# A change to a kernel

A Trainium2 kernel in raw Bass. Each change is traced through the code before it is run; then its result is given, and at the end why.

## The inputs

From the reference program:

~~~python
D_MODEL = 1024
BATCH = 1
SEQ = 1024
DEPTH = 2
DEC_BATCH = 8
DEC_SEQ = 8
PAST_LEN = 512
PAGE_SIZE = 128
N_META = 16
N_EVEN = (DEPTH + 1) // 2
N_ODD = DEPTH // 2
CONV_A_CH = D_MODEL // 2
CONV_A_WIDTH = 31
N_HEADS_B = 8
HEAD_DIM_B = (D_MODEL // 2) // N_HEADS_B
ATT_B_CH = N_HEADS_B * HEAD_DIM_B
Q_BLOCK = 128
FORGET_BIAS_INIT = 3.0
SCONV_CH = D_MODEL // 2
SCONV_WIDTH = 3
POOL_CH = D_MODEL // 2
POOL_WINDOWS = (2, 4, 8, 16)
N_POOL_GROUPS = len(POOL_WINDOWS)
POOL_GROUP_CH = POOL_CH // N_POOL_GROUPS
POOL_HIST = max(POOL_WINDOWS) - 1
D_FF = ((8 * D_MODEL // 3 + 255) // 256) * 256
EVEN_IN = 2 * CONV_A_CH + 3 * ATT_B_CH + N_HEADS_B
EVEN_MIX = CONV_A_CH + ATT_B_CH
ODD_IN = 3 * SCONV_CH + POOL_CH
ODD_MIX = SCONV_CH + POOL_CH
DEEPNORM_ALPHA = float((2 * DEPTH) ** 0.25)
DEEPNORM_BETA = float((8 * DEPTH) ** -0.25)
LN_EPS = 1e-5
kernel_name = "hybrid_conformer_fox_shortconv_pool_step"
~~~

The reference program's inputs, by name, type and shape:

~~~text
x_prompt: float32 [1, 1024, 1024]
x_sample: float32 [8, 8, 1024]
cache_k: float32 [40, 1, 128, 8, 64]
cache_v: float32 [40, 1, 128, 8, 64]
cache_logf: float32 [40, 1, 128, 8]
page_table: int32 [8, 4]
state_conv_a: float32 [8, 1, 30, 512]
state_sconv: float32 [8, 1, 2, 512]
state_pool: float32 [8, 1, 15, 512]
meta_tokens: float32 [16, 1024]
w_in_even: float32 [1, 1024, 2568]
b_forget: float32 [1, 8]
w_dw_a: float32 [1, 31, 512]
b_dw_a: float32 [1, 512]
ln_a_g: float32 [1, 512]
ln_a_b: float32 [1, 512]
w_out_even: float32 [1, 1024, 1024]
w_in_odd: float32 [1, 1024, 2048]
w_sconv: float32 [1, 3, 512]
w_pool_mix: float32 [1, 4, 128, 128]
pool_scale: float32 [1, 512]
w_out_odd: float32 [1, 1024, 1024]
ln_mix_g: float32 [2, 1024]
ln_mix_b: float32 [2, 1024]
w_ffn_gate: float32 [2, 1024, 2816]
w_ffn_up: float32 [2, 1024, 2816]
w_ffn_down: float32 [2, 2816, 1024]
ln_ffn_g: float32 [2, 1024]
ln_ffn_b: float32 [2, 1024]
~~~

## The kernel

This version passes the check below. Parts that the changes do not touch are left out, as marked.

~~~python
from contextlib import ExitStack
import numpy as np
import concourse.bass as bass
from concourse import mybir
F32 = mybir.dt.float32
F32R = mybir.dt.float32r
I32 = mybir.dt.int32
ALU = mybir.AluOpType
ACT = mybir.ActivationFunctionType
AX_X = mybir.AxisListType.X
P = 128
D = 1024
KT = D // P
META, SEQ = 16, 1024
TP = META + SEQ
NS, NQ = 8, 8
T = TP + NS * NQ
NC = 3
C = T // NC
HALF = D // 2
HT = HALF // P
NH, HD = 8, 64
CW, SW, PW = 31, 3, 16
HA, HS, HP = CW - 1, SW - 1, PW - 1
# ... lines 25 to 32 left out
NTT = (T + P - 1) // P
EA, ES, EP = HA + TP + NS * (HA + NQ), HS + TP + NS * (HS + NQ), HP + TP + NS * (HP + NQ)
R_DW, R_BDW, R_LAG, R_LAB, R_SC, R_PS = 0, 31, 32, 33, 34, 37
R_MG, R_MB, R_FG, R_FB, R_ALL = 38, 42, 46, 50, 54
# ... lines 37 to 48 left out
TU_X, TU_PAR, TU_SA, TU_A, TU_KV, TU_LF, TU_LFS, TU_ST, TU_Y = 0, 18, 19, 21, 23, 41, 42, 43, 45
# ... lines 50 to 74 left out
def build(nc, t):
    ctx = ExitStack()
    with ctx:
# ... lines 78 to 81 left out
        def sem(name):
            return ctx.enter_context(nc.semaphore(name))
        CST, o = at("CST", 16512, [P, K_SEL])
        PRT, o = at("PRT", o, [P, HT, R_ALL])
# ... lines 86 to 91 left out
        AH, o = at("AH", A0, [P, KT, T], F32R)
        AL, B0 = at("AL", o, [P, KT, T], F32R)
        R0 = B0 + 12 * T * 4
        QKV, _ = at("QKV", B0, [P, 12, T])
        AEXT, o = at("AEXT", R0, [P, HT, EA])
        CACC, _ = at("CACC", o, [P, T])
        STA, o = at("STA", B0 + 11 * T * 4, [HA, HALF])
        STB, _ = at("STB", o, [NS * NQ, HALF])
        S, o = at("S", R0 + 26400, [P, 2, C])
        HF, _ = at("HF", o, [P, 2, C])
        ACMP, _ = at("ACMP", o, [P, HT, NS, NQ])
        SELC, _ = at("SELC", o, [P, NS, NH, NQ])
# ... lines 104 to 107 left out
        HH, o = at("HH", B0, [P, 2, T], F32R)
        HL, o = at("HL", o, [P, 2, T], F32R)
        Y, o = at("Y", o, [P, KT, T])
# ... lines 111 to 114 left out
        YCA, o = at("YCA", B0 + 8 * T * 4, [P, HT, C])
# ... lines 116 to 121 left out
        PIN, o = at("PIN", o, [R_ALL, HALF])
        SIN, o = at("SIN", o, [P, 2, HALF])
        STG, o = at("STG", A0, [P, 4, HALF])
        LFZ, o = at("LFZ", o, [NH, 3, T])
        LFC, o = at("LFC", o, [NH, TP])
        LCH, o = at("LCH", o, [NH, TP], F32R)
        LCL, o = at("LCL", o, [NH, TP], F32R)
        LFO, o = at("LFO", o, [P, NTT, NH])
# ... lines 130 to 135 left out
        VP, o = at("VP", o, [P, 2, NTT, P])
        PT, o = at("PT", o, [P, 2, NTT, P])
        KS2, o = at("KS2", o, [96, 2, TP], F32R)
        QBA, o = at("QBA", o, [32, TP])
# ... lines 140 to 155 left out
        MIX, o = at("MIX", B0, [P, HT, ES + T + EP])
        YEXT, BG, PEXT = MIX[:, :, 0:ES], MIX[:, :, ES:ES + T], MIX[:, :, ES + T:]
        assert (ES + T + EP) * 4 <= 4 * T * 4
        T1, o = at("T1", o, [P, EP + 1])
        T2, o = at("T2", o, [P, EP + 1])
        DH, o = at("DH", o, [P, T], F32R)
        WMR, _ = at("WMR", o, [P, HT, P])
        DL, o = at("DL", o, [P, T], F32R)
# ... lines 164 to 170 left out
        YO, _ = at("YO", A0, [P, 4, D])
        PS = ctx.enter_context(nc.psum_tensor("PS", [P, 8, 512], F32))
        XT = nc.dram_tensor("x_spill", [P, KT, T], F32, kind="Internal").ap()
        LFD = nc.dram_tensor("lf_spill", [NS * NH, NQ], F32, kind="Internal").ap()
# ... lines 175 to 181 left out
        def history(tile, h, k, s0, n):
            v = tile[:, k, h + TP:h + TP + NS * (h + NQ)].rearrange("p (s e) -> p s e", s=NS)
            return v[:, s0:s0 + n, 0:h]
        def by_seq(ap):
            return ap.rearrange("p (s e) -> p s e", s=NS)
        def row(k, r):
            return PRT[:, k % HT, r + k // HT:r + k // HT + 1]
# ... lines 189 to 191 left out
        w_hi, w_lo = sem("w_hi"), sem("w_lo")
        t_done, t_free = sem("t_done"), sem("t_free")
        x_hi, x0_ready, xt_copy = sem("x_hi"), sem("x0_ready"), sem("xt_copy")
        xt_sent = [sem("xt_sent0"), sem("xt_sent1")]
        gu_done, s_ready, gu_free = sem("gu_done"), sem("s_ready"), sem("gu_free")
        hh_ready, h_ready = sem("hh_ready"), sem("h_ready")
        d_done, d_free = sem("d_done"), sem("d_free")
        acmp_ready, sta_sent, acc_step, acc_done, conv_done = (sem("acmp_ready"), sem("sta_sent"), sem("acc_step"),
# ... lines 200 to 207 stand in the diff
        qk_done, nm_ready, exp_done, rc_ready, pn_ready = (sem("qk_done"), sem("nm_ready"), sem("exp_done"),
                                                           sem("rc_ready"), sem("pn_ready"))
        ta_done, tb_done, pta_ready, ptb_ready = sem("ta_done"), sem("tb_done"), sem("pta_ready"), sem("ptb_ready")
        pv_done, att_evac = sem("pv_done"), sem("att_evac")
        lfr_in, lfs_page, lfs_in, sel_in, cs_ready, cq_ready, sel_ready = (
            sem("lfr_in"), sem("lfs_page"), sem("lfs_in"), sem("sel_in"), sem("cs_ready"), sem("cq_ready"), sem("sel_ready"))
        kr_in, vr_in = [sem("kr_in0"), sem("kr_in1")], [sem("vr_in0"), sem("vr_in1")]
# ... lines 215 to 221 left out
        m_ready, y_in = sem("m_ready"), [sem(f"y_in{i}") for i in range(KT)]
        ln_part, ln_sum, ln_mean, ln_cen, ln_sq, ln_sum2, ln_var, ln_sd, ln_rs, ln_nrm = (
            sem("ln_part"), sem("ln_sum"), sem("ln_mean"), sem("ln_cen"), sem("ln_sq"), sem("ln_sum2"), sem("ln_var"),
            sem("ln_sd"), sem("ln_rs"), sem("ln_nrm"))
        ln_xf, ln_hi, x_ready, xt_spill = sem("ln_xf"), sem("ln_hi"), sem("x_ready"), sem("xt_spill")
        od_in, od_zero, wm_in, wm_hi, wm_lo, od_t = (sem("od_in"), sem("od_zero"), sem("wm_in"), sem("wm_hi"),
                                                     sem("wm_lo"), sem("od_t"))
# ... lines 229 to 235 stand in the diff
        w_out = [t[n][0].rearrange("(k p) n -> p k n", p=P) for n in ("w_out_even", "w_out_odd")]
        w_g = [t["w_ffn_gate"][i].rearrange("(k p) n -> p k n", p=P) for i in range(2)]
        w_u = [t["w_ffn_up"][i].rearrange("(k p) n -> p k n", p=P) for i in range(2)]
        w_d = [t["w_ffn_down"][i] for i in range(2)]
        def raw_cols(pos):
            return RAW[:, pos, :].rearrange("p (k m) -> p k m", k=KT)
        def token_pieces(i):
            lo, hi = i * P, min((i + 1) * P, T)
            spans = [(0, META, "meta_tokens"), (META, TP, "x_prompt"), (TP, T, "x_sample")]
# ... lines 245 to 248 left out
        xin_count = [16 * sum(len(token_pieces(j)) for j in range(i % 3, i + 1, 3)) for i in range(NTT)]
        tw = [min(P, T - i * P) for i in range(NTT)]
# ... lines 251 to 253 left out
        def att_units():
            na = nb = 0
            for a in range(36):
                i = ORDER[(a // 9) % 2][a % 9]
                groups = (i + 4) // 4
                yield a, (a // 9) % 2, a // 18, i, (P if i < 8 else META), min(P * (i + 1), TP), na, nb
# ... lines 260 to 274 left out
        def _(sp):
            def load(n, pos, src):
                sp.wait_ge(w_lo, n - 3)
                sp.dma_start(raw_cols(pos) if len(src.shape) == 3 else RAW[:, pos, :], src).then_inc(w_loaded[pos], 16)
            def cols(w, m):
                return w[:, :, bass.ds(m * P, P)]
            sp.dma_start(CST[:], t["consts"][:, 0:K_SEL]).then_inc(s_cst, 16)
            for i in range(NTT):
                if i >= 3:
# ... lines 284 to 291 stand in the diff
            with sp.Fori(0, 3) as it:
                for n in range(4):
                    load(2 * ST_QKV + 4 * it + n, n, cols(w_ug, 4 * it + n + 2 * HT))
            for n in range(4):
                load(2 * ST_OUT0 + n, (2 * ST_OUT0 + n) % 4, w_out[0][:, :, n * P:(n + 1) * P])
            kv = [t[n][0, 0].rearrange("t h d -> t (h d)") for n in ("k_prompt", "v_prompt")]
            kvs = [t[n].rearrange("s a q h d -> (s a q) (h d)") for n in ("k_sample", "v_sample")]
            for i in range(NTT):
                for j in range(2):
                    u = 2 * i + j
                    sp.wait_ge(t_free, 4 + TU_KV + u + 1)
                    if i < 8:
                        sp.dma_start(kv[j][i * P:(i + 1) * P, :], STG[:, u % 4, :]).then_inc(stg_sent[u % 4], 16)
                    else:
                        sp.dma_start(kv[j][i * P:TP, :], STG[0:META, u % 4, :]).then_inc(stg_sent[u % 4], 16)
                        sp.dma_start(kvs[j], STG[META:META + NS * NQ, u % 4, :]).then_inc(stg_sent[u % 4], 16)
# ... lines 308 to 310 left out
            with sp.Fori(0, 2) as it:
                sp.wait_ge(pv_done, 1 + 36 * it)
                for j in range(2):
                    c = bass.ds((2 * it + j) * P, P)
                    sp.dma_start(VP[:, j, 0:8, :], vd[0:8 * P].rearrange("(b p) n -> p b n", p=P)[:, :, c]).then_inc(vp_ready[j], 16)
                    sp.dma_start(VP[0:META, j, 8, :], vd[8 * P:TP, c]).then_inc(vp_ready[j], 16)
# ... lines 317 to 333 left out
            with sp.Fori(0, NS // 2 - 1) as it:
# ... lines 335 to 340 left out
            def ffn_weights(f):
# ... lines 342 to 348 left out
                with sp.Fori(0, NG // 2) as it:
# ... lines 350 to 368 left out
        def _(gp):
# ... lines 370 to 375 left out
            for i in range(2):
                gp.dma_start(SIN[0:4 * HA, i, :], sca[4 * HA * i:4 * HA * (i + 1), :]).then_inc(s_sin, 16)
# ... lines 378 to 381 left out
            gp.memset(AEXT[:, :, 0:HA], 0.0).then_inc(ext_zero, 1)
            gp.dma_start(t["conv_a_sample"][:, 0, 0:HA - NQ, :], t["state_conv_a"][:, 0, NQ:HA, :]).then_inc(pool_out, 16)
            gp.dma_start(t["pool_sample"][:, 0, 0:HP - NQ, :], t["state_pool"][:, 0, NQ:HP, :]).then_inc(pool_out, 16)
            for i in range(NTT):
# ... lines 386 to 388 left out
            with gp.Fori(0, NS) as s:
# ... lines 390 to 393 left out
            gp.wait_ge(gu_free, 2 + GU_QKV)
            for k in range(HT):
                gp.tensor_copy(ACMP[:, k, :, :], sample_cols(AEXT, HA, k)).then_inc(acmp_ready, 1)
            gp.wait_ge(t_free, 4 + TU_A + 1)
            gp.dma_start(t["conv_a_prompt"][0, 0], STA[:]).then_inc(sta_sent, 16)
            gp.wait_ge(t_free, 4 + TU_A + 2)
            for s in range(NS):
                gp.dma_start(t["conv_a_sample"][s, 0, HA - NQ:HA, :], STB[s * NQ:(s + 1) * NQ, :]).then_inc(sta_sent, 16)
            k, acc, tmp, steps = HT - 1, HF[:].rearrange("p b n -> p (b n)"), S[:].rearrange("p b n -> p (b n)"), [0]
            def pool_op(ins):
                steps[0] += 1
                ins.then_inc(pool_step, 1)
                gp.wait_ge(pool_step, steps[0])
            for lo, hi in ((0, TP // 2), (TP // 2, TP)):
                m = hi - lo
                pieces = [(acc[:, 0:m], tmp[:, 0:m], lambda j: prompt_cols(AEXT, HA, k, lo, hi, HA - j))]
                if hi == TP:
                    pieces.append((by_seq(acc[:, m:m + NS * NQ]), by_seq(tmp[:, m:m + NS * NQ]), lambda j: sample_cols(AEXT, HA, k, HA - j)))
                for j in range(CW):
                    for out, part, src in pieces:
                        if j == 0:
                            pool_op(gp.tensor_scalar(out, src(j), row(k, R_DW), row(k, R_BDW), ALU.mult, ALU.add))
                        else:
                            pool_op(gp.tensor_scalar(part, src(j), row(k, R_DW + j), 1.0, ALU.mult, ALU.mult))
# ... lines 418 to 441 stand in the diff
            with gp.Fori(0, 2) as it:
                for a, h2, j, i, m, n, _, _ in ATT:
                    gp.wait_ge(rc_ready, 36 * it + a + 1)
                    gp.nop(nofuse=True)
                    gp.tensor_scalar(PB[0:m, a % 3, 0:n], PB[0:m, a % 3, 0:n], ST4[0:m, 2, a:a + 1], 1.0,
                                     ALU.mult, ALU.mult).then_inc(pn_ready, 1)
            gp.wait_ge(att_evac, 1 + 72)
            gp.dma_start(SELC[:].rearrange("p s h q -> p (s h q)"), t["consts"][:, K_SEL:K_ALL]).then_inc(sel_in, 16)
            gp.dma_start(LFS[:, PAST:KS], LFD).then_inc(lfs_in, 16)
# ... lines 451 to 462 left out
            with gp.Fori(0, NC) as it:
                cc = bass.ds(it * C, C)
                gp.wait_ge(la_var, it + 1)
                gp.tensor_tensor(YSA[:], AEXT[:, 0:2, cc], AEXT[:, 2:4, cc], ALU.add).then_inc(la_sum, 1)
# ... lines 467 to 525 left out
            def store_y(c):
                n = sum(len(YPIECES[x]) for x in range(c))
                for a, w in YPIECES[c]:
                    gp.wait_ge(t_free, 4 + TU_Y + 2 * (n + 1))
                    dst = t["y_prompt"][0, a - META:a - META + w, :] if a < TP else t["y_sample"].rearrange("s q d -> (s q) d")
# ... lines 531 to 537 left out
        def _(pe):
# ... lines 539 to 541 left out
            def mm3(out, wh, wl, xh, xl, first, last):
                pe.matmul(out, wh, xh, start=first, stop=False)
                pe.matmul(out, wh, xl, start=False, stop=False)
                return pe.matmul(out, wl, xh, start=False, stop=last)
            def transposes(u, bank, pieces):
                pe.wait_ge(t_free, u + 1)
                for out, src, idn in pieces:
                    m = pe.transpose(out, src, idn)
                m.then_inc(t_done, 1)
            def gu_stage(stage, pos, unit, par, before=None):
                pe.wait_ge(w_lo, 2 * stage + 2)
                for c in range(NC):
                    if before:
                        before(c)
                    pe.wait_ge(gu_free, unit + c + 1)
                    for w in range(2):
                        out = PS[:, 2 * ((par + c) % 2) + w, 0:C]
                        for k in range(KT):
                            ks = slice(k * P, (k + 1) * P)
                            m = mm3(out, WHI[:, pos + w, ks], WLO[:, pos + w, ks], AH[:, k, chunk(c)], AL[:, k, chunk(c)],
                                    k == 0, k == KT - 1)
                    m.then_inc(gu_done, 1)
# ... lines 564 to 577 left out
            def gu_unit(pos, unit, par, c):
                pe.wait_ge(gu_free, unit + 1)
                for w in range(2):
                    for k in range(KT):
                        ks = slice(k * P, (k + 1) * P)
                        m = mm3(PS[:, 2 * par + w, 0:C], WHI[:, pos + w, ks], WLO[:, pos + w, ks], AH[:, k, chunk(c)], AL[:, k, chunk(c)],
                                k == 0, k == KT - 1)
                m.then_inc(gu_done, 1)
            def gu_stage(stage, pos, unit, par, before=None):
                pe.wait_ge(w_lo, 2 * stage + 2)
                for c in range(NC):
                    if before:
                        before(c)
                    gu_unit(pos, unit + c, (par + c) % 2, c)
            def head(ln, st, unit):
# ... lines 593 to 595 left out
                for c in range(NC):
                    pe.wait_ge(x_ready, 12 * ln + 4 * (c + 1))
                    for j in range(2):
                        pe.wait_ge(w_lo, 2 * (st + j) + 2)
                        gu_unit(2 * (st + j) % 4, unit + 2 * c + j, j, c)
                        if j == 0 and c == 0:
                            mean(ln, 2)
# ... lines 603 to 614 stand in the diff
                                      for j in range(HT)])
            pe.wait_ge(s_sin, 32)
            for i in range(2):
# ... lines 618 to 628 stand in the diff
            pe.wait_ge(acmp_ready, HT)
            u = TU_A + 1
            transposes(u, 4 + u % 4, [(PS[0:NS * NQ, 4 + u % 4, k * P:(k + 1) * P], ACMP[:, k, :, :].rearrange("p s e -> p (s e)"), IDN)
                                      for k in range(HT)])
            with pe.Fori(0, 3) as it:
                for j in range(2):
                    gu_stage(ST_QKV + 2 * it + j, 2 * j, GU_QKV + 6 * it + 3 * j, 3 * j)
            pe.wait_ge(wf_lo, 1)
            pe.wait_ge(t_free, 4 + TU_KV)
            for c in range(NC):
                for k in range(KT):
                    m = mm3(PS[0:NH, 4 + c, 0:C], WFH[:, k, :], WFL[:, k, :], AH[:, k, chunk(c)], AL[:, k, chunk(c)], k == 0, k == KT - 1)
                m.then_inc(f_done, 1)
            pe.wait_ge(gu_free, 2 + GU_FF0)
            pe.wait_ge(f_act, NC)
            for i in range(NTT):
# ... lines 645 to 649 left out
            u = TU_LF
            transposes(u, 4 + u % 4, [(PS[0:tw[i], 4 + u % 4, NH * i:NH * (i + 1)], LFZ[:, 2, i * P:i * P + tw[i]], IDN[0:NH, 0:NH])
                                      for i in range(NTT)])
            pe.wait_ge(t_free, 4 + TU_LF + 1)
            pe.wait_ge(idr_ready, 2)
            def scores(it, a, h2, j, i, m, n, na, nb):
# ... lines 656 to 662 left out
                for b in range((n + 511) // 512):
# ... lines 664 to 670 left out
                    mm = pe.matmul(out, QS2[:, h2, ms], KS2[:, h2, lo:hi], start=False, stop=True)
# ... lines 672 to 698 left out
            with pe.Fori(0, 2) as it:
# ... lines 700 to 710 left out
            pe.wait_ge(t_free, 4 + TU_LFS + 1)
            pe.wait_ge(qbd_zero, 2)
            def turn_keys(s, j, loads):
                pe.wait_ge(kr_in[j], 64 * loads)
# ... lines 715 to 732 left out
            def sample_values(s, j, loads):
# ... lines 734 to 741 left out
                pe.wait_ge(vr_in[j], 80 * loads)
# ... lines 743 to 755 left out
            with pe.Fori(0, NC) as it:
# ... lines 757 to 760 left out
            def out_product(layer, st, dn):
                for q in range(4):
                    pos = 2 * (st + q) % 4
                    pe.wait_ge(w_lo, 2 * (st + q) + 2)
# ... lines 765 to 776 left out
            def ffn(f):
# ... lines 778 to 780 left out
                def down(g, par, last=False):
                    pos = 2 * (st + 3 * par + 2) % 4
                    pe.wait_ge(w_lo, 2 * (st + 3 * g) + 6)
                    for c in range(NC):
                        if last and c == 2:
# ... lines 786 to 795 left out
                def group(g, par, last=False):
                    for j in range(2):
                        gu_stage(st + 3 * g + j, 2 * (st + 3 * par + j) % 4, gu + 6 * g + 3 * j, 3 * j)
                    down(g, par, last)
                head(2 * f, st, gu)
                down(0, 0)
                with pe.Fori(0, NG // 2 - 1) as it:
# ... lines 803 to 805 left out
                group(NG - 1, 0, last=True)
            out_product(0, ST_OUT0, DN_OUT0)
            ffn(0)
            def mix(i):
                pe.wait_ge(gu_free, 2 + GU_ODD + 6 * (i + 1))
# ... lines 811 to 820 left out
            for i in range(HT):
                if i:
                    gu_stage(ST_ODD + 2 * i, 2 * ST_ODD % 4, GU_ODD + 6 * i, 0)
# ... lines 824 to 833 left out
                if i:
                    gu_stage(ST_ODD + 2 * i + 1, (2 * ST_ODD + 2) % 4, GU_ODD + 6 * i + 3, 1)
                if i == 0:
                    pe.wait_ge(wm_lo, 1)
                    pe.wait_ge(t_free, 4 + TU_ST + 2)
# ... lines 839 to 844 left out
            pe.wait_ge(gu_free, 2 + GU_FF1 + 6 * NG)
# ... lines 846 to 861 left out
        def _(act):
# ... lines 863 to 870 left out
            def split(stage, pos, it2=None):
                for j in range(2):
                    n = 2 * stage + j
                    act.wait_ge(w_loaded[pos + j], 16 * it2 if it2 is not None else 16 * (n // 4 + 1))
                    act.copy(WHI[:, pos + j, :], RAW[:, pos + j, :]).then_inc(w_hi, 1)
            def loads(stage_base, it):
                return stage_base // 2 + it + 1
            def x_tile(i):
                for h in range(2):
                    u = 2 * i + h
                    act.wait_ge(t_done, u + 1)
                    src = PS[:, 4 + u % 4, :].rearrange("p (k n) -> p k n", k=4)[:, :, 0:tw[i]]
                    act.copy(AH[:, 4 * h:4 * h + 4, i * P:i * P + tw[i]], src).then_inc(x_hi, 1)
# ... lines 884 to 902 stand in the diff
            act.wait_ge(xt_sent[1], 16 * 4)
            act.wait_ge(t_free, 4 + TU_A)
            for it in range(3):
                for j in range(2):
                    st = ST_QKV + 2 * it + j
                    split(st + 1, 2 * (1 - j))
                    for c in range(NC):
                        gated(GU_QKV + 6 * it + 3 * j + c, (3 * j + c) % 2, ACT.Copy, S, QKV[:, 4 * it + 2 * j, chunk(c)])
            act.wait_ge(f_done, NC)
            act.wait_ge(s_bf, 16)
            for c in range(NC):
                act.activation(LFZ[:, 0, chunk(c)], PS[0:NH, 4 + c, 0:C], ACT.Identity, bias=BF[:, 0:1]).then_inc(f_act, 1)
            act.wait_ge(f_act, NC)
            act.activation(LFZ[:, 1, :], LFZ[:, 0, :], ACT.Abs).then_inc(f_act, 1)
            act.wait_ge(f_act, NC + 1)
            act.activation(LFZ[:, 1, :], LFZ[:, 1, :], ACT.Exp, scale=-1.0).then_inc(f_act, 1)
            act.wait_ge(f_act, NC + 2)
# ... lines 920 to 925 stand in the diff
            def expo(it, a, h2, j, i, m, n, na, nb):
                base = (0, 3)[a % 2]
                act.wait_ge(nm_ready, 36 * it + a + 1)
                src = PS[0:m, base:base + (n + 511) // 512, :].rearrange("p b n -> p (b n)")[:, 0:n]
                act.activation(PB[0:m, a % 3, 0:n], src, ACT.Exp, bias=ST4[0:m, 0, a:a + 1],
                               accum_out=ST4[0:m, 1, a:a + 1]).then_inc(exp_done, 1)
# ... lines 932 to 951 left out
            with act.Fori(0, 2) as it:
# ... lines 953 to 999 left out
            with act.Fori(0, NC) as it:
# ... lines 1001 to 1010 left out
                for k in range(HT):
                    act.activation(AEXT[:, k, cc], YCA[:, k, :], ACT.Silu, bias=row(k, R_LAB), scale=row(k, R_LAG)).then_inc(la_act, 1)
# ... lines 1013 to 1017 left out
            for c in range(NC):
                for q in range(4):
                    src = AEXT if q < 2 else QKV
# ... lines 1021 to 1032 left out
            def finish(ln, c):
                k, layer, cc = 3 * ln + c, ln // 2, chunk(c)
                g, b = ((R_MG, R_MB), (R_FG, R_FB))[ln % 2]
                for q in range(5):
                    if q < 4:
                        act.wait_ge(ln_nrm, 4 * k + q + 1)
                        for o in (2 * q, 2 * q + 1):
                            last = act.activation(Y[:, o, cc], Y[:, o, cc], ACT.Identity, bias=row(o, b + 2 * layer), scale=row(o, g + 2 * layer))
                        last.then_inc(ln_xf, 1)
# ... lines 1042 to 1062 left out
            def out_product(st, dn):
                for q in range(4):
                    if q:
                        act.wait_ge(d_done, dn + 6 * q)
                    split(st + q + 1, 2 * (st + q + 1) % 4)
            def hidden(g, f, gu, j, c, u=None):
                u = 3 * j + c if u is None else u
                v, par = 66 * f + 6 * g + u, u % 2
                gated(gu + 6 * g + u, par, ACT.Silu, S)
                act.wait_ge(gu_free, 2 + gu + 6 * g + u + 1)
                act.copy(HH[:, j, chunk(c)], HF[:, par, :]).then_inc(hh_ready, 1)
            def ffn(f):
                st, gu, dn = ffn_units(f)
                def split_next():
                    act.wait_ge(d_done, dn)
                    split(st + 1, 2 * (st + 1) % 4)
                head(2 * f, split_next, lambda j, c: hidden(0, f, gu, j, c, 2 * c + j), lambda: split(st + 2, 2 * (st + 2) % 4))
                split(st + 3, 2 * (st + 3) % 4)
                def group(it, par, last=False):
                    g = 2 * it + (1 if par else 2)
                    for j in range(3):
# ... lines 1084 to 1086 left out
                        for e in range(0 if last and j == 2 else 2):
# ... lines 1088 to 1092 left out
                with act.Fori(0, NG // 2 - 1) as it:
# ... lines 1094 to 1096 left out
                group(NG // 2 - 1, 0, last=f == 1)
# ... lines 1098 to 1103 left out
            def odd_unit(i, n, j, c):
                if j == 0:
                    gated(GU_ODD + 6 * i + n, n % 2, ACT.Copy, S)
                else:
                    gated(GU_ODD + 6 * i + n, n % 2, ACT.Copy, S, BG[:, i, chunk(c)])
            def odd_next():
                act.wait_ge(d_done, DN_OUT1)
                split(ST_ODD + 1, (2 * ST_ODD + 2) % 4)
            head(1, odd_next, lambda j, c: odd_unit(0, 2 * c + j, j, c), lambda: split(ST_ODD + 2, 2 * ST_ODD % 4))
            act.wait_ge(xt_spill, 48)
            for i in range(HT):
                for j in range(2 if i else 0):
                    split(ST_ODD + 2 * i + j + 1, 2 * (ST_ODD + j + 1) % 4)
# ... lines 1117 to 1124 left out
                act.copy(DH[:], DF[i][:, 0:T]).then_inc(dh_ready, 1)
# ... lines 1126 to 1130 left out
            act.wait_ge(oc_done, HT)
# ... lines 1132 to 1147 left out
        def _(dve):
            dve.sem_inc(t_free, 4)
            dve.sem_inc(gu_free, 2)
# ... lines 1151 to 1159 left out
            def split_slot(n, pos, j):
                dve.wait_ge(w_hi, n + j + 1)
                low(WLO[:, pos + j, :], RAW[:, pos + j, :], WHI[:, pos + j, :]).then_inc(w_lo, 1)
            def split(n, pos):
                for j in range(2):
                    split_slot(n, pos, j)
            def split_stage(s):
                split(2 * s, 2 * s % 4)
            def x_tile(i):
                for h in range(2):
                    u, cols = 2 * i + h, slice(i * P, i * P + tw[i])
# ... lines 1171 to 1191 stand in the diff
                if (c + 1) * C > TP:
                    last = op(sample_cols(tile, h, k), slice(TP - lo, C), True)
                return last
            def product(par, s_tile):
                def op(out, cols, seq):
                    a, b = PS[:, 2 * par + 1, cols], s_tile[:, par, cols]
                    return dve.tensor_tensor(out, by_seq(a) if seq else a, by_seq(b) if seq else b, ALU.mult)
                return op
            def plain(par):
                def op(out, cols, seq):
# ... lines 1202 to 1211 stand in the diff
                    for j in range(CW):
                        if steps:
                            dve.wait_ge(acc_step, steps)
                        acc_p, acc_s = CACC[:, 0:TP], by_seq(CACC[:, TP:T])
                        in_p, in_s = prompt_cols(AEXT, HA, k, 0, TP, HA - j), sample_cols(AEXT, HA, k, HA - j)
                        if j == 0:
                            for acc, src in ((acc_p, in_p), (acc_s, in_s)):
# ... lines 1219 to 1221 left out
                            for acc, src in ((acc_p, in_p), (acc_s, in_s)):
                                dve.scalar_tensor_tensor(acc, src, row(k, R_DW + j), acc, ALU.mult, ALU.add).then_inc(acc_step, 1)
                            steps += 2
                        else:
                            dve.scalar_tensor_tensor(acc_p, in_p, row(k, R_DW + j), acc_p, ALU.mult, ALU.add)
                            dve.scalar_tensor_tensor(acc_s, in_s, row(k, R_DW + j), acc_s, ALU.mult, ALU.add).then_inc(acc_done, 1)
                            dve.wait_ge(acc_done, k + 1)
# ... lines 1229 to 1241 stand in the diff
            for u, tile, rows in ((TU_A, STA, HA), (TU_A + 1, STB, NS * NQ)):
                dve.wait_ge(t_done, u + 1)
                dve.tensor_copy(tile[:], PS[0:rows, 4 + u % 4, :]).then_inc(t_free, 1)
            for q in range(6):
                split_stage(ST_QKV + q + 1)
                if q == 5:
                    dve.wait_ge(sta_sent, 16 * (1 + NS))
                for c in range(NC):
                    n = 3 * q + c
                    dve.wait_ge(s_ready, GU_QKV + n + 1)
                    dve.tensor_copy(QKV[:, 2 * q + 1, chunk(c)], PS[:, 2 * (n % 2) + 1, 0:C]).then_inc(gu_free, 1)
                    for _ in range(TAPS):
# ... lines 1254 to 1259 stand in the diff
            dve.tensor_tensor_scan(LFC[:], CST[0:NH, K_ONE:K_ONE + 1].to_broadcast([NH, TP]), LFZ[:, 2, 0:TP], 0.0,
                                   ALU.mult, ALU.add).then_inc(c_ready, 1)
            dve.wait_ge(c_hi, 1)
            low(LCL[:], LFC[:], LCH[:]).then_inc(c_lo, 1)
            for n in range(2 * NTT):
                u = TU_KV + n
                dve.wait_ge(t_done, u + 1)
# ... lines 1267 to 1269 left out
                dve.tensor_copy(STG[0:rows, n % 4, :], PS[0:rows, 4 + u % 4, :]).then_inc(t_free, 1)
            u = TU_LF
            dve.wait_ge(t_done, u + 1)
            dve.tensor_copy(LFO[:, 0:8, :], PS[:, 4 + u % 4, 0:8 * NH].rearrange("p (b h) -> p b h", b=8))
            dve.tensor_copy(LFO[0:tw[8], 8, :], PS[0:tw[8], 4 + u % 4, 8 * NH:9 * NH]).then_inc(t_free, 1)
# ... lines 1275 to 1282 left out
            def turned(it, a, h2, j, i, m, n, na, nb):
# ... lines 1284 to 1287 left out
                if i == 8:
                    dve.wait_ge(ta_done, NA * it + na + 2)
                    dve.tensor_copy(PT[0:META, a % 2, 8, 0:m], PS[0:META, 5, 0:m]).then_inc(pta_ready, 1)
            dve.wait_ge(ab_open, 1)
            def head_low(it, x, part):
                h2 = x % 2
                own, other = slice(HD * h2, HD * (h2 + 1)), slice(HD * (1 - h2), HD * (2 - h2))
                if part == 0:
                    dve.wait_ge(qk_hi, 16 * it + 4 * x + 1)
                    src = QKV[own, bass.ds(2 * it + x // 2 + HT, 1), 0:TP].rearrange("p a n -> p (a n)")
                    low(KS2[0:HD, h2, :], src, KS1[own, h2, :]).then_inc(qk_lo, 1)
# ... lines 1299 to 1302 left out
                else:
                    dve.tensor_scalar(QS2[64:96, h2, :], QBA[:], CST[0:32, bass.ds(K_MSK + 4 * it + x, 1)], None, ALU.mult).then_inc(qk_lo, 1)
            with dve.Fori(0, 2) as it:
# ... lines 1306 to 1316 left out
            dve.wait_ge(t_done, TU_LFS + 1)
            dve.tensor_copy(LFS[:, 0:PAST], PS[0:64, 6, :]).then_inc(t_free, 1)
            dve.wait_ge(t_free, 4 + TU_LFS + 1)
# ... lines 1320 to 1334 left out
            with dve.Fori(0, NC) as it:
                softmax(2 * it, 0)
                dve.wait_ge(la_mean, it + 1)
                for q in range(2):
                    qs = slice(2 * q, 2 * q + 2)
                    dve.tensor_tensor(YCA[:, qs, :], AEXT[:, qs, bass.ds(it * C, C)], two(PS[:, 7, 0:C]), ALU.subtract).then_inc(la_cen, 1)
# ... lines 1341 to 1349 left out
            for c in range(NC):
                for q in range(4):
                    src, qs = AEXT if q < 2 else QKV, slice(2 * q, 2 * q + 2)
# ... lines 1353 to 1392 left out
            def out_product(layer, st, dn):
                for q in range(4):
                    split_stage(st + q + 1)
# ... lines 1396 to 1405 left out
            def hidden(g, f, gu, j, c, u=None):
                u = 3 * j + c if u is None else u
                unit, v, par = gu + 6 * g + u, 66 * f + 6 * g + u, u % 2
                dve.wait_ge(s_ready, unit + 1)
                dve.tensor_tensor(HF[:, par, :], S[:, par, :], PS[:, 2 * par + 1, 0:C], ALU.mult).then_inc(gu_free, 1)
                dve.wait_ge(hh_ready, v + 1)
                low(HL[:, j, chunk(c)], HF[:, par, :], HH[:, j, chunk(c)]).then_inc(h_ready, 1)
            def down(g, f, dn, split_slot, first=False, last=False):
                for c in range(NC):
                    for o in range(KT):
                        n = 8 * c + o
                        if last and c == 2 and o % 2 == 0:
# ... lines 1418 to 1426 left out
            def ffn(f):
                st, gu, dn = ffn_units(f)
                head(2 * f, lambda: split_stage(st + 1), lambda j, c: hidden(0, f, gu, j, c, 2 * c + j), lambda: split_stage(st + 2))
                down(0, f, dn, lambda j: split_slot(2 * (st + 3), 2 * (st + 3) % 4, j), first=True)
                def group(it, par, last=False):
                    g = 2 * it + (1 if par else 2)
                    s0 = st + (3 if par else 6)
                    for j in range(2):
                        split(2 * (s0 + j + 1) + 12 * it, 2 * (s0 + j + 1) % 4)
                        for c in range(NC):
                            hidden(g, f, gu, j, c)
                    down(g, f, dn, lambda j: None if last and f == 1 else split_slot(2 * (s0 + 3) + 12 * it, 2 * (s0 + 3) % 4, j), last=last)
                with dve.Fori(0, NG // 2 - 1) as it:
# ... lines 1440 to 1442 left out
                group(NG // 2 - 1, 0, last=True)
# ... lines 1444 to 1457 left out
            def odd_unit(i, n, j, c):
                dve.wait_ge(s_ready, GU_ODD + 6 * i + n + 1)
                if j == 0:
                    to_ext(YEXT, HS, i, c, product(n % 2, S)).then_inc(gu_free, 1)
                else:
                    to_ext(PEXT, HP, i, c, plain(n % 2)).then_inc(gu_free, 1)
            head(1, lambda: split_stage(ST_ODD + 1), lambda j, c: odd_unit(0, 2 * c + j, j, c), lambda: split_stage(ST_ODD + 2))
            dve.wait_ge(xt_spill, 48)
            for u, bank, tile, h in ((TU_ST, 7, YEXT, HS), (TU_ST + 1, 4, PEXT, HP)):
                dve.wait_ge(t_done, u + 1)
                for k in range(HT):
                    last = dve.tensor_copy(history(tile, h, k, 0, NS), by_seq(PS[:, bank, NS * h * k:NS * h * (k + 1)]))
                last.then_inc(t_free, 1)
            dve.wait_ge(od_zero, 2)
            for i in range(HT):
                for j in range(2 if i else 0):
                    split_stage(ST_ODD + 2 * i + j + 1)
                    for c in range(NC):
                        odd_unit(i, 3 * j + c, j, c)
                if i == 0:
                    dve.wait_ge(wm_hi, 1)
                    low(WML[:], WMR[:], WMH[:]).then_inc(wm_lo, 1)
                    dve.wait_ge(t_free, 4 + TU_ST + 2)
                if i:
                    dve.wait_ge(ot_done, i)
                dve.wait_ge(gu_free, 2 + GU_ODD + 6 * (i + 1))
                y_new, p_new = sample_cols(YEXT, HS, i), sample_cols(PEXT, HP, i)
                dve.tensor_copy(by_seq(CMP[:, 0:NS * HS]), y_new[:, :, NQ - HS:])
                dve.tensor_copy(by_seq(CMP[:, NS * HS:]), p_new).then_inc(cmp_ready, 1)
# ... lines 1487 to 1489 left out
                for j in range(SW):
                    for acc, src in ((T1[:, 0:TP], prompt_cols(YEXT, HS, i, 0, TP, HS - j)),
                                     (by_seq(T1[:, TP:T]), sample_cols(YEXT, HS, i, HS - j))):
# ... lines 1493 to 1496 left out
                dve.tensor_tensor(BG[:, i, :], BG[:, i, :], T1[:, 0:T], ALU.mult).then_inc(oc_done, 1)
# ... lines 1498 to 1508 left out
                dve.scalar_tensor_tensor(by_seq(df[:, TP:T]), sums, 1.0 / w, p_new, ALU.mult, ALU.subtract).then_inc(df_ready, 1)
# ... lines 1510 to 1512 left out
                low(DL[:], df[:, 0:T], DH[:]).then_inc(dl_ready, 1)
# ... lines 1514 to 1522 left out
            def y_rows(c):
                n = sum(len(YPIECES[x]) for x in range(c))
                for a, w in YPIECES[c]:
                    for h in range(2):
                        u = 2 * n + h
                        dve.wait_ge(t_done, TU_Y + u + 1)
                        if n >= 4:
                            dve.wait_ge(yo_sent[n % 4], 16 * (n // 4))
                        dve.tensor_copy(YO[0:w, n % 4, h * HALF:(h + 1) * HALF], PS[0:w, u % 4, :]).then_inc(t_free, 1)
# ... lines 1532 to 1544 left out
_OUTS = [("y_prompt", (1, SEQ, D)), ("y_sample", (NS, NQ, D)), ("k_prompt", (1, 1, TP, NH, HD)), ("v_prompt", (1, 1, TP, NH, HD)),
         ("logf_prompt", (1, 1, TP, NH)), ("conv_a_prompt", (1, 1, HA, HALF)), ("sconv_prompt", (1, 1, HS, HALF)),
         ("pool_prompt", (1, 1, HP, HALF)), ("k_sample", (NS, 1, NQ, NH, HD)), ("v_sample", (NS, 1, NQ, NH, HD)),
         ("logf_sample", (NS, 1, NQ, NH)), ("conv_a_sample", (NS, 1, HA, HALF)), ("sconv_sample", (NS, 1, HS, HALF)),
         ("pool_sample", (NS, 1, HP, HALF))]
def kernel(**inputs):
# ... lines 1551 to 1562 left out
    return tuple(r.results[0][f"out_{name}"] for name, _ in _OUTS)
~~~

## The check

Each version is built for the chip and then run in the instruction-level simulator with its race detector on. The run must end, and the outputs must be finite and agree with the reference within bounds. A version can fail by a data race, a semaphore race, a deadlock, NaN or inf, wrong values, a read of memory that it has not written, or a refusal by the build. The simulator fills memory that was never written with NaN and refuses most reads of bytes that still belong to an earlier tile. The race detector takes semaphore waits and drains, with what follows from them, as order. Queue order serves between TensorE's matmuls and transposes, except in the row-tile case below; on another engine it does not order a compute instruction's write after an earlier compute instruction's read, whatever the distance. It also counts as data races, when nothing orders them, two engines on one PSUM bank and 32-partition quadrant, reads included; two matmuls from different row tiles of one tiling mode into one bank and quadrant; and two Pool instructions in which different Q7 cores both read or both write the same 16 partitions, the cores being counted from each operand's start partition. A wait on an engine's compute instruction covers its earlier compute instructions. Most reads of SBUF or PSUM bytes last written under another tensor's name are refused, padding included.

## Change 1, to the kernel above

~~~diff
--- before.py
+++ after.py
@@ -200,8 +200,8 @@
                                                               sem("acc_done"), sem("conv_done"))
         wf_hi, wf_lo, f_done, f_act, lf_ready, lfo_ready = (sem("wf_hi"), sem("wf_lo"), sem("f_done"), sem("f_act"),
                                                             sem("lf_ready"), sem("lfo_ready"))
-        c_ready, c_hi, c_lo, kb_sent, kb_zero, lfd_sent = (sem("c_ready"), sem("c_hi"), sem("c_lo"), sem("kb_sent"),
-                                                           sem("kb_zero"), sem("lfd_sent"))
+        c_ready, c_hi, c_lo, kb_sent, kb_fill, lfd_sent = (sem("c_ready"), sem("c_hi"), sem("c_lo"), sem("kb_sent"),
+                                                           sem("kb_fill"), sem("lfd_sent"))
         stg_ready, stg_sent, ab_open = sem("stg_ready"), [sem(f"stg_sent{i}") for i in range(4)], sem("ab_open")
         idr_ready, qk_hi, qk_lo = sem("idr_ready"), sem("qk_hi"), sem("qk_lo")
         vp_ready = [sem("vp_ready0"), sem("vp_ready1")]
@@ -229,7 +229,7 @@
         cmp_ready, ot_done, ot_free, os_sent, df_ready, dh_ready, dl_ready, mix_done, mix_evac, tap = (
             sem("cmp_ready"), sem("ot_done"), sem("ot_free"), sem("os_sent"), sem("df_ready"), sem("dh_ready"),
             sem("dl_ready"), sem("mix_done"), sem("mix_evac"), sem("tap"))
-        oc_done, pool_step = sem("oc_done"), sem("pool_step")
+        oc_done, pool_step, lf_out = sem("oc_done"), sem("pool_step"), sem("lf_out")
         yo_sent, pool_out = [sem("yo_sent0"), sem("yo_sent1"), sem("yo_sent2"), sem("yo_sent3")], sem("pool_out")
         w_ug = t["w_in_even"][0].rearrange("(k p) n -> p k n", p=P)
         w_odd = t["w_in_odd"][0].rearrange("(k p) n -> p k n", p=P)
@@ -284,8 +284,8 @@
                     sp.wait_ge(t_done, 2 * (i - 2))
                 for r, n, name, first in token_pieces(i):
                     sp.dma_start(XIN[r:r + n, i % 3, :], xsrc[name][first:first + n, :]).then_inc(s_xin[i % 3], 16)
-                if i == 2:
-                    for n in range(4):
+                if i in (2, 5):
+                    for n in (0, 1) if i == 2 else (2, 3):
                         sp.dma_start(raw_cols(n), cols(w_ug, (1 - n % 2) * HT + n // 2)).then_inc(w_loaded[n], 16)
             for n in range(4, 8):
                 load(n, n % 4, cols(w_ug, (1 - n % 2) * HT + n // 2))
@@ -418,24 +418,10 @@
                             pool_op(gp.tensor_tensor(out, out, part, ALU.add))
                 n = m + (NS * NQ if hi == TP else 0)
                 pool_op(gp.tensor_copy(AEXT[:, k, lo:lo + n], acc[:, 0:n]))
-            gp.wait_ge(t_free, 4 + TU_LF + 1)
-            gp.dma_start(t["logf_prompt"][0, 0, 0:8 * P].rearrange("(b p) h -> p b h", p=P), LFO[:, 0:8, :]).then_inc(pool_out, 16)
-            gp.dma_start(t["logf_prompt"][0, 0, 8 * P:TP], LFO[0:META, 8, :]).then_inc(pool_out, 16)
-            gp.dma_start(t["logf_sample"].rearrange("s a q h -> (s a q) h"), LFO[META:META + NS * NQ, 8, :]).then_inc(pool_out, 16)
-            gp.dma_start(LFD.rearrange("(s h) q -> h s q", s=NS), by_seq(LFZ[:, 2, TP:T])).then_inc(lfd_sent, 16)
-            gp.memset(KS2[64:96, :, :].bitcast(F32), 1.0).then_inc(kb_zero, 1)
-            gp.wait_ge(kb_zero, 1)
-            gp.memset(QBA[:], -1.0).then_inc(kb_zero, 1)
-            gp.wait_ge(kb_zero, 2)
-            gp.wait_ge(c_lo, 1)
-            for j in range(2):
-                gp.dma_start(KS2[64:72, j, :], LCH[:]).then_inc(kb_sent, 16)
-                gp.dma_start(KS2[72:80, j, :], LCL[:]).then_inc(kb_sent, 16)
-            gp.dma_start(QBA[16:24, :], LCH[:].bitcast(F32)).then_inc(kb_sent, 16)
-            gp.dma_start(QBA[24:32, :], LCL[:].bitcast(F32)).then_inc(kb_sent, 16)
             gp.wait_ge(kb_sent, 96)
             gp.wait_ge(lfd_sent, 16)
-            gp.wait_ge(pool_out, 16 * 5)
+            gp.wait_ge(pool_out, 16 * 2)
+            gp.wait_ge(lf_out, 16 * 3)
             for i in range(4):
                 gp.wait_ge(stg_sent[i], 16 * STG_ALL[i])
             gp.sem_inc(ab_open, 1)
@@ -603,12 +589,19 @@
                         if j == 0 and c == 1:
                             variance(ln, 2)
             pe.wait_ge(s_cst, 16)
-            for i in range(NTT):
+            def x_turn(i):
                 pe.wait_ge(s_xin[i % 3], xin_count[i])
                 for h in range(2):
                     u = 2 * i + h
                     transposes(u, 4 + u % 4, [(PS[:, 4 + u % 4, P * j:P * j + tw[i]], XIN[0:tw[i], i % 3, (4 * h + j) * P:(4 * h + j + 1) * P],
                                                IDN[0:tw[i], 0:tw[i]]) for j in range(4)])
+            for c in range(NC):
+                for i in range(3 * c, 3 * c + 3):
+                    x_turn(i)
+                if c == 0:
+                    pe.wait_ge(w_lo, 2)
+                pe.wait_ge(t_free, 4 + 6 * (c + 1))
+                gu_unit(0, c, c % 2, c)
             pe.wait_ge(s_par, 160)
             u = TU_PAR
             transposes(u, 4 + u % 4, [(PS[:, 4 + u % 4, R_ALL * j:R_ALL * (j + 1)], PIN[:, j * P:(j + 1) * P], IDN[0:R_ALL, 0:R_ALL])
@@ -618,11 +611,8 @@
                 u, n = TU_SA + i, 4 * HA
                 transposes(u, 4 + u % 4, [(PS[:, 4 + u % 4, n * j:n * (j + 1)], SIN[0:n, i, j * P:(j + 1) * P], IDN[0:n, 0:n])
                                           for j in range(HT)])
-            with pe.Fori(0, 2) as it:
-                for j in range(2):
-                    def x_split(c):
-                        pe.wait_ge(t_free, 4 + 6 * (c + 1))
-                    gu_stage(2 * it + j, 2 * j, 6 * it + 3 * j, 3 * j, x_split)
+            for k in range(1, HT):
+                gu_stage(k, 2 * k % 4, 3 * k, 3 * k)
             pe.wait_ge(gu_free, 2 + GU_QKV)
             u = TU_A
             transposes(u, 4 + u % 4, [(PS[0:HA, 4 + u % 4, k * P:(k + 1) * P], AEXT[:, k, TP:HA + TP], IDN) for k in range(HT)])
@@ -884,19 +874,19 @@
                     if i >= 2:
                         act.wait_ge(xt_sent[i % 2], 16 * (i // 2))
                     act.copy(XTT[:, i % 2, 4 * h:4 * h + 4, 0:tw[i]], src).then_inc(xt_copy, 1)
-            for i in range(3):
-                x_tile(i)
-            split(0, 0)
-            for i in range(3, NTT):
-                x_tile(i)
             def gated(unit, par, func, s_tile, bank0_to=None):
                 act.wait_ge(gu_done, unit + 1)
                 act.activation(s_tile[:, par, :] if bank0_to is None else bank0_to, PS[:, 2 * par, 0:C], func).then_inc(s_ready, 1)
-            with act.Fori(0, 2) as it:
-                for j in range(2):
-                    split(2 * it + j + 1, 2 * (1 - j), loads(0, it) if j == 0 else loads(2, it))
-                    for c in range(NC):
-                        gated(6 * it + 3 * j + c, (3 * j + c) % 2, ACT.Sigmoid, S)
+            for c in range(NC):
+                for i in range(3 * c, 3 * c + 3):
+                    x_tile(i)
+                if c != 1:
+                    split(c // 2, c)
+                gated(c, c % 2, ACT.Sigmoid, S)
+            for k in range(1, HT):
+                split(k + 1, 2 * (k + 1) % 4)
+                for c in range(NC):
+                    gated(3 * k + c, (3 * k + c) % 2, ACT.Sigmoid, S)
             act.wait_ge(s_wf, 16)
             act.copy(WFH[:], WFR[:]).then_inc(wf_hi, 1)
             act.wait_ge(xt_sent[0], 16 * 5)
@@ -920,6 +910,18 @@
             act.activation(LFZ[:, 1, :], LFZ[:, 1, :], ACT.Ln, bias=1.0).then_inc(f_act, 1)
             act.wait_ge(c_ready, 1)
             act.copy(LCH[:], LFC[:]).then_inc(c_hi, 1)
+            act.wait_ge(kb_fill, 2)
+            act.wait_ge(c_lo, 1)
+            for j in range(2):
+                act.dma_start(KS2[64:72, j, :].bitcast(F32), LCH[:].bitcast(F32)).then_inc(kb_sent, 16)
+                act.dma_start(KS2[72:80, j, :].bitcast(F32), LCL[:].bitcast(F32)).then_inc(kb_sent, 16)
+            act.dma_start(QBA[16:24, :], LCH[:].bitcast(F32)).then_inc(kb_sent, 16)
+            act.dma_start(QBA[24:32, :], LCL[:].bitcast(F32)).then_inc(kb_sent, 16)
+            act.dma_start(LFD.rearrange("(s h) q -> h s q", s=NS), LFZ[:, 2, TP:T].rearrange("p (s e) -> p s e", s=NS)).then_inc(lfd_sent, 16)
+            act.wait_ge(t_free, 4 + TU_LF + 1)
+            act.dma_start(t["logf_prompt"][0, 0, 0:8 * P].rearrange("(b p) h -> p b h", p=P), LFO[:, 0:8, :]).then_inc(lf_out, 16)
+            act.dma_start(t["logf_prompt"][0, 0, 8 * P:TP], LFO[0:META, 8, :]).then_inc(lf_out, 16)
+            act.dma_start(t["logf_sample"].rearrange("s a q h -> (s a q) h"), LFO[META:META + NS * NQ, 8, :]).then_inc(lf_out, 16)
             act.wait_ge(ab_open, 1)
             act.copy(IDR[:], IDN).then_inc(idr_ready, 1)
             act.copy(MKR[:], CST[:, K_MASK:K_MASK + P]).then_inc(idr_ready, 1)
@@ -1171,21 +1173,6 @@
                     dve.wait_ge(xt_copy, u + 1)
                     src = PS[:, 4 + u % 4, :].rearrange("p (k n) -> p k n", k=4)[:, :, 0:tw[i]]
                     low(AL[:, 4 * h:4 * h + 4, cols], src, AH[:, 4 * h:4 * h + 4, cols]).then_inc(t_free, 1)
-            for i in range(3):
-                x_tile(i)
-            split_stage(0)
-            for i in range(3, NTT):
-                x_tile(i)
-            u = TU_PAR
-            dve.wait_ge(t_done, u + 1)
-            dve.tensor_copy(PRT[:], PS[:, 4 + u % 4, 0:HT * R_ALL].rearrange("p (k n) -> p k n", k=HT)).then_inc(t_free, 1)
-            for i in range(2):
-                u = TU_SA + i
-                dve.wait_ge(t_done, u + 1)
-                for k in range(HT):
-                    src = PS[:, 4 + u % 4, 4 * HA * k:4 * HA * (k + 1)].rearrange("p (s e) -> p s e", s=4)
-                    last = dve.tensor_copy(history(AEXT, HA, k, 4 * i, 4), src)
-                last.then_inc(t_free, 1)
             def to_ext(tile, h, k, c, op):
                 lo, hi = c * C, min((c + 1) * C, TP)
                 last = op(prompt_cols(tile, h, k, lo, hi), slice(0, hi - lo), False)
@@ -1202,10 +1189,31 @@
                     a = PS[:, 2 * par + 1, cols]
                     return dve.tensor_copy(out, by_seq(a) if seq else a)
                 return op
+            def gated_a(k, c):
+                n = 3 * k + c
+                dve.wait_ge(s_ready, n + 1)
+                to_ext(AEXT, HA, k, c, product(n % 2, S)).then_inc(gu_free, 1)
+            for c in range(NC):
+                for i in range(3 * c, 3 * c + 3):
+                    x_tile(i)
+                if c != 1:
+                    split_stage(c // 2)
+                gated_a(0, c)
+            u = TU_PAR
+            dve.wait_ge(t_done, u + 1)
+            dve.tensor_copy(PRT[:], PS[:, 4 + u % 4, 0:HT * R_ALL].rearrange("p (k n) -> p k n", k=HT)).then_inc(t_free, 1)
+            for i in range(2):
+                u = TU_SA + i
+                dve.wait_ge(t_done, u + 1)
+                for k in range(HT):
+                    src = PS[:, 4 + u % 4, 4 * HA * k:4 * HA * (k + 1)].rearrange("p (s e) -> p s e", s=4)
+                    last = dve.tensor_copy(history(AEXT, HA, k, 4 * i, 4), src)
+                last.then_inc(t_free, 1)
             def taps():
                 steps = 0
                 for k in range(HT - 1):
                     dve.wait_ge(ext_zero, 1)
+                    dve.wait_ge(t_free, 4 + TU_A)
                     dve.wait_ge(gu_free, 2 + 3 * (k + 1))
                     if k:
                         dve.wait_ge(conv_done, k)
@@ -1229,13 +1237,11 @@
                             dve.tensor_copy(AEXT[:, k, 0:T], CACC[:]).then_inc(conv_done, 1)
                         yield
             conv = taps()
-            for k in range(HT):
+            for k in range(1, HT):
                 split_stage(k + 1)
                 for c in range(NC):
-                    n = 3 * k + c
-                    dve.wait_ge(s_ready, n + 1)
-                    to_ext(AEXT, HA, k, c, product(n % 2, S)).then_inc(gu_free, 1)
-                    for _ in range(3 if k else 0):
+                    gated_a(k, c)
+                    for _ in range(3):
                         next(conv)
             dve.wait_ge(wf_hi, 1)
             low(WFL[:], WFR[:], WFH[:]).then_inc(wf_lo, 1)
@@ -1254,6 +1260,9 @@
                         next(conv, None)
             for _ in conv:
                 pass
+            dve.wait_ge(f_done, NC)
+            dve.memset(KS2[64:96, :, :].bitcast(F32), 1.0).then_inc(kb_fill, 1)
+            dve.memset(QBA[:], -1.0).then_inc(kb_fill, 1)
             dve.wait_ge(f_act, NC + 3)
             dve.scalar_tensor_tensor(LFZ[:, 2, :], LFZ[:, 0, :], 0.0, LFZ[:, 1, :], ALU.min, ALU.subtract).then_inc(lf_ready, 1)
             dve.wait_ge(lf_ready, 1)
~~~

### Trace

1. Hunks in order.
 - Semaphore `kb_zero` becomes `kb_fill`, and `lf_out` is added.
 - SP loads RAW slots 0 and 1 at `i == 2` and slots 2 and 3 at `i == 5`.
 - Pool loses the logf, LFD, KS2 and QBA work. It waits `pool_out` 32 and `lf_out` 48.
 - PE interleaves x transposes (banks 4-7) with the stage 0 units (banks 0-3) and unrolls stages 1-3.
 - ACT interleaves `x_tile`, `split` and `gated` the same way, then issues nine DMAs plus the LFD DMA order from its own queue (six kb, one LFD, three logf).
 - DVE interleaves x tiles with `gated_a(0, c)`, moves the PRT and history copies after them, adds a `t_free` wait in `taps`, and memsets KS2[64:96] and QBA.

2. SP order. At i=5, SP waits `t_done` 2*(5-2)=6, which is tiles 0-2 turned, and PE needs no weights for those. At i=8 it waits 12, tiles 0-5. PE turns tiles 3-5 after unit 0, which needs only slots 0 and 1, issued at i=2. Slots 2 and 3 are first needed by `split(1, 2)` at c=2. `load(4)` waits `w_lo` 1, so RAW slot 0 has been consumed; `load(7)` waits 4. No cycle on this side.

3. First trip, c=0. PE turns tiles 0-2 (u=0..5, banks 4,5,6,7,4,5), with waits on `t_free` u+1 and 4 initially given. It then waits `w_lo` 2 and `t_free` 10. ACT does x tiles 0-2, `split(0, 0)` with `w_loaded[0..1]` at 16, then waits `gu_done` 1. DVE does tiles 0-2 (`t_free` 10), `split_stage(0)` (`w_lo` 2), then waits `s_ready` 1. PE proceeds and every wait is fed. C is 1104/3=368, and chunk 0 ends at column 368, inside the 384 columns of tiles 0-2.

4. Middle and last trips. c=1: columns 368-735 need tiles to 767, and `t_free` 16 gives tiles 0-5. `c != 1` skips the split on both ACT and DVE. c=2: `t_free` 22 gives all nine tiles; both sides run stage 1 at pos 2. ACT splits before `gated(2)` and DVE low-splits before `gated_a(0, 2)`, and neither needs unit 2. PE runs unit 2 on `gu_free` 3, given by unit 0. The progression is live.

5. Weight slots rewritten. Can `split(2, 0)` overwrite WHI while stage 0 reads it? ACT runs it after `gated(2)`, which waited `gu_done` 3, all of stage 0. For k=3, `split(4, 0)` follows `gated(8)`, so stage 2 is finished. DVE's WLO writes follow `s_ready` of the same unit, itself after `gu_done`. Load counts: stage 4 has n=8, wait 16*3=48, matching the third load of slot 0. Stage 3, n=6: 32, the second. These agree with the former `loads` arithmetic.

6. S and PSUM parity. Unit n reuses par n%2. For k=1, c=0 `(3*1+0)%2` is 1 and PE passes par 3, with `(par + c) % 2` also 1. Unit 2 used 0, so parity alternates. ACT's write to S follows `gu_done` n+1, and PE had waited `gu_free` n+1, so unit n-2's product is complete. ACT reads bank 2*par, DVE bank 2*par+1: different banks. The turned banks 4-7 have ACT copies then DVE `low` after `xt_copy`.

7. Does writing AEXT and S earlier hit input staging? AEXT starts at R0 = B0+52992 and S at R0+26400. XIN, XTT, PIN and SIN offsets begin in lines left out. The Pool memset of AEXT[:, :, 0:HA] and the history copies already ran beside that staging, and ACT waits `xt_sent` before writing QKV at B0, which is consistent with staging in the QKV area. The deciding offsets are not printed; no overlap is shown.

8. History and PRT on DVE. `taps` reads PRT and the sample history soon after their writes on the same engine. `gu_free` 5 for k=0 now counts only units that precede those copies, so it no longer covers them. The new `dve.wait_ge(t_free, 4 + TU_A)` is 25: 4, plus 18 x turns, PRT, and two SA turns, the last incremented by the history copy. Covered. PE's PAR and SA turns need `t_free` 19, 20 and 21, all met by x tiles. DVE reaches them after `gated_a(0, 2)`. Pool's wait on `gu_free` 14 covers them for its own taps. Conv steps remain 3*3*3.

9. KS2 and QBA fills. These follow STG in the A0 chain, which overlays AH/AL, though lines 130 to 135 are out. Was anything under them still read? PE's last reads of AH/AL are the f products; `dve.wait_ge(f_done, NC)` stands before both memsets. DVE's own old writes there are ordered through `t_free`, PE and `f_done`. The former order after Pool's S/HF taps is gone; whether KS2 reaches S/HF is not printed, and nothing shown puts it there. VectorE may write SBUF partitions 64-95 and 0-31.

10. ACT DMAs. `kb_fill` 2 orders the fills before the partial overwrites of rows 64-79 and 16-31. `c_lo` 1 comes from DVE after `c_hi`, so LCH and LCL are both complete. The Trainium skill's DMA page says a float32r destination always casts and casting is SWDGE only; all six kb transfers bitcast both float32r sides to F32, so this suits the ACT queue. KS2 already received F32-bitcast writes. LFZ slot 2 is ready: DVE waited `lf_ready` before the scan behind `c_ready`. The LFD rearrangement matches on both sides, h, s, q.

11. LFO and waits. `t_free` 4+41+1 is 46, incremented by DVE after the second LFO copy. Does ACT's block there starve DVE? DVE needs `c_hi`, already given, `t_done` from PE, and `stg_sent` from SP. PE's KV turns need `f_act`, given earlier. ACT next waited for `ab_open` anyway. DVE's memsets precede its `f_act` NC+3 wait, so `kb_fill` arrives. Pool needs 6*16=96, 16, 2*16, and 3*16: each exact. `ab_open` then protects PE and DVE readers of KS2 and QBA.

12. Is `pool_out` waited later with a total counting the three moved stores? Both early stores remain at 32, and no later printed line uses it; omitted tails do not decide.

13. Weighing. Definitions precede uses: `gu_unit` in PE, `product` and `to_ext` in DVE. The riskiest new access is the DVE fill of KS2 over the former AL bytes, closed by the `f_done` wait; next is the tap read of history, closed by `t_free` 25. Residual risk lies in the unprinted offsets. The forecast is a pass.

Verdict before the run: it passes the check (chance of passing: 79 in 100).

### Result

The version passed the check.

## Why change 1 passed

A near version failed with a data race:

~~~text
RaceCondition: Single-core race (core 0)
READ(PRT_50) without proper synchronization with prior op WRITE(PRT_50) which is DVE instruction #27, but this READ is only synchronized with DVE instructions through #26.
Prior Instruction I-14443 : DVE TensorCopy wait:S[t_done]>=19 out=[dt.float32@PRT_50_set:[[216, 128], [1, 216]]] in=[dt.float32@PS_set+3072:[[4096, 128], [1, 216]]]  update:S[t_free]++1
[cut]
~~~

From that version to this one:

~~~diff
--- before.py
+++ after.py
@@ -230,5 +230,5 @@
             sem("cmp_ready"), sem("ot_done"), sem("ot_free"), sem("os_sent"), sem("df_ready"), sem("dh_ready"),
             sem("dl_ready"), sem("mix_done"), sem("mix_evac"), sem("tap"))
-        oc_done, pool_step = sem("oc_done"), sem("pool_step")
+        oc_done, pool_step, lf_out = sem("oc_done"), sem("pool_step"), sem("lf_out")
         yo_sent, pool_out = [sem("yo_sent0"), sem("yo_sent1"), sem("yo_sent2"), sem("yo_sent3")], sem("pool_out")
         w_ug = t["w_in_even"][0].rearrange("(k p) n -> p k n", p=P)
@@ -421,5 +421,6 @@
             gp.wait_ge(kb_sent, 96)
             gp.wait_ge(lfd_sent, 16)
-            gp.wait_ge(pool_out, 16 * 5)
+            gp.wait_ge(pool_out, 16 * 2)
+            gp.wait_ge(lf_out, 16 * 3)
             for i in range(4):
                 gp.wait_ge(stg_sent[i], 16 * STG_ALL[i])
@@ -919,7 +920,7 @@
             act.dma_start(LFD.rearrange("(s h) q -> h s q", s=NS), LFZ[:, 2, TP:T].rearrange("p (s e) -> p s e", s=NS)).then_inc(lfd_sent, 16)
             act.wait_ge(t_free, 4 + TU_LF + 1)
-            act.dma_start(t["logf_prompt"][0, 0, 0:8 * P].rearrange("(b p) h -> p b h", p=P), LFO[:, 0:8, :]).then_inc(pool_out, 16)
-            act.dma_start(t["logf_prompt"][0, 0, 8 * P:TP], LFO[0:META, 8, :]).then_inc(pool_out, 16)
-            act.dma_start(t["logf_sample"].rearrange("s a q h -> (s a q) h"), LFO[META:META + NS * NQ, 8, :]).then_inc(pool_out, 16)
+            act.dma_start(t["logf_prompt"][0, 0, 0:8 * P].rearrange("(b p) h -> p b h", p=P), LFO[:, 0:8, :]).then_inc(lf_out, 16)
+            act.dma_start(t["logf_prompt"][0, 0, 8 * P:TP], LFO[0:META, 8, :]).then_inc(lf_out, 16)
+            act.dma_start(t["logf_sample"].rearrange("s a q h -> (s a q) h"), LFO[META:META + NS * NQ, 8, :]).then_inc(lf_out, 16)
             act.wait_ge(ab_open, 1)
             act.copy(IDR[:], IDN).then_inc(idr_ready, 1)
@@ -1213,4 +1214,5 @@
                 for k in range(HT - 1):
                     dve.wait_ge(ext_zero, 1)
+                    dve.wait_ge(t_free, 4 + TU_A)
                     dve.wait_ge(gu_free, 2 + 3 * (k + 1))
                     if k:
~~~

The easiest place to break was the first convolution tap on DVE, which reads `row(k, R_DW)` out of PRT. In the old kernel the copy into PRT came before the k=0 products, so `dve.wait_ge(gu_free, 2 + 3 * (k + 1))`, 5 at k=0, also covered it. Now `gated_a(0, c)` runs first, and a `gu_free` of 5 ends before that copy.

`dve.wait_ge(t_free, 4 + TU_A)` keeps it right. It waits for 25, which is 4, plus 18 x turns, the PRT copy and two history copies.

The near version lacked that wait. Its message names DVE #27, the TensorCopy into PRT with `t_done>=19`, and says the read is ordered only through #26. Taking `low` as one instruction, 18 x-tile lows, 4 split lows and 4 `to_ext` operations make 26, exactly where `gu_free` 5 ends. The reader is cut from the message; the first tap is the likely one.

The message gives the rule: queue order alone does not cover this read. The Trainium skill's Vector engine page likewise denies that DRAIN makes a same-engine read-after-write safe, but says one intervening DVE op removed the stale read. Several stand here, so harm on a chip is doubtful and not run. The move of the logf stores to `lf_out` also differs; no run isolates it.

The trace in hindsight. The forecast was right. Step 8 decided it: it saw that `gu_free` 5 no longer covers the PRT and history copies and closed both with `t_free` 25.

Step 10 is false in "all six kb transfers bitcast both float32r sides to F32": the four KS2 transfers do, while the two into QBA have only a float32r source, QBA being F32. Its conclusion stands.

Steps 7 and 9 rested on left-out offsets for the staging and for KS2; the pass settles those overlaps for the checker. Step 12 leaned on omitted tails for later `pool_out` totals, also settled. Step 13 named history for the tap risk, while the near run failed on PRT, which the same wait covers.

To carry over. When a copy is moved behind the work whose semaphore used to cover it, recount which instructions that wait now reaches, for a reader on the same Vector queue too, and find the wait that covers the moved copy.
